# A change to a kernel

A Trainium2 kernel in raw Bass. Each change is traced through the code before it is run; then its result is given, and at the end why.

## The inputs

From the reference program:

~~~python
D_MODEL = 1024
BATCH = 1
SEQ = 512
DEPTH = 2
CHUNK = 64
N_MIXERS = 2
EPS = 1e-6
RET_HEADS = 4
RET_QK_DIM = D_MODEL // RET_HEADS
RET_V_DIM = 2 * D_MODEL // RET_HEADS
RET_QK_WIDTH = RET_HEADS * RET_QK_DIM
RET_WIDTH = RET_HEADS * RET_V_DIM
ROPE_BASE = 10000.0
ATT_HEADS = 16
ATT_HEAD_DIM = 2 * D_MODEL // ATT_HEADS
ATT_WIDTH = ATT_HEADS * ATT_HEAD_DIM
LEFT_CHUNKS = 8
BAND = (LEFT_CHUNKS + 1) * CHUNK
MAX_REL = 2 * CHUNK
N_RET_LAYERS = (DEPTH + 1) // 2
N_ATT_LAYERS = DEPTH // 2
DEPTH_2 = 1
D_MIX = 1024
GDN_HEADS = 4
GDN_HEAD_DIM = 128
GDN_WIDTH = 512
GDN_CONV = 4
GDN_CHUNK = 64
DSA_HEADS = 4
DSA_HEAD_DIM = 64
DSA_WIDTH = 256
DSA_Q_RANK = 256
DSA_KV_RANK = 128
IDX_HEADS = 4
IDX_DIM = 64
DSA_TOPK_MAX = 256
Q_BLOCK = 128
CONV_CH = 256
CONV_WIDTH = 31
MEM_LEN = 256
XA_HEADS = 4
XA_HEAD_DIM = 128
XA_WIDTH = 512
D_FF = 4 * D_MODEL
N_IN = 3 * GDN_WIDTH + GDN_WIDTH + 2 * GDN_HEADS + DSA_Q_RANK + DSA_KV_RANK + IDX_DIM + IDX_HEADS + 2 * CONV_CH
def setup_inputs(seed=0):
    out = dict(first_inputs(seed))
    for name, value in second_inputs(seed + 1).items():
        if name != "x":
            out[name + "_2"] = value
    return out
def setup_inputs(seed=0):
    import zlib
    import numpy as np
    out = dict(_drawn_inputs(seed))
    spreads = {}
    factors = {'att_q_g': 6.611,
     'att_k_g': 7.118,
     'norm_mix_2': 3.734,
     'gdn_norm_2': 8.0,
     'dsa_q_norm_2': 8.0,
     'dsa_k_norm_2': 8.0,
     'conv_dw_b_2': 6.028,
     'conv_ln_g_2': 28.724,
     'conv_ln_b_2': 22.474,
     'norm_mem_2': 8.0,
     'norm_cross_2': 8.0,
     'xa_q_norm_2': 8.0,
     'xa_k_norm_2': 8.0,
     'norm_mlp_2': 12.751}
    for name, (base, spread) in spreads.items():
        noise = np.random.default_rng([zlib.crc32(name.encode()), seed]).standard_normal(out[name].shape)
        drawn = base * np.exp(spread * noise) if base else spread * noise
        out[name] = __import__('jax').numpy.asarray(drawn.astype(out[name].dtype))
    for name, factor in factors.items():
        out[name] = (out[name] * factor).astype(out[name].dtype)
    return out
~~~

## The kernel

This version passes the check below. Parts that the changes do not touch are left out, as marked.

~~~python
from contextlib import ExitStack
import numpy as np
import concourse.bass as bass
from concourse import mybir
ALU = mybir.AluOpType
ACT = mybir.ActivationFunctionType
AX = mybir.AxisListType
F32 = mybir.dt.float32
F32R = mybir.dt.float32r
I32 = mybir.dt.int32
P = 128
D = 1024
S = 512
KT = D // P
NT = S // P
# ... lines 16 to 24 left out
MEM = 256
XH, XD = 4, 128
# ... lines 27 to 37 left out
PI_BELOW = 3.1415925
FINAL = 'mlp_out1'
DIRECT_2 = ['mem_2', 'w_in_2', 'dsa_w_qb_2', 'dsa_w_qi_2', 'dsa_w_kvb_2', 'w_out_2', 'xa_wq_2', 'xa_wkv_2', 'xa_wo_2', 'mlp_w1_2', 'mlp_w2_2']
REGION = 108 * 1024
# ... lines 42 to 48 stand in the diff
    ("c", KT), ("norm_g0", KT), ("norm_g1", KT), ("ada_b0", 3 * KT), ("ada_b1", 3 * KT),
    ("ret_gn_g", 2 * KT), ("att_q_g", 1), ("att_k_g", 1), ("norm_mix", KT), ("norm_mem", KT),
    ("norm_cross", KT), ("norm_mlp", KT), ("gdn_conv", 12 * GDN_TAPS), ("gdn_a_log", GH),
    ("gdn_dt_bias", GH), ("gdn_norm", 1), ("dsa_q_norm", 1), ("dsa_k_norm", 1),
# ... lines 53 to 62 left out
CONST = {"ident": (0, P), "causal": (P, P), "cumsum": (2 * P, P), "halves": (3 * P, 2)}
NCONST = 3 * P + 2
class Steps:
# ... lines 66 to 68 left out
    def done(self, name=None):
        self.count += 1
        if name is not None:
            self.marks[name] = (self.count, self.loop)
        return self.sem, 1
# ... lines 74 to 80 left out
    def at(self, name, i=None):
        value, loop = self.known.get(name, (1, None))
        if loop is None:
            return self.sem, value
        per, start, first = self.known["loop " + loop]
        return self.sem, (i - first) * per + value
# ... lines 87 to 91 left out
    def after(self, name, turns):
        value, loop = self.known.get(name, (1, None))
        per, start, first = self.known.get("loop " + str(loop), (0, 0, 0))
        return self.sem, (turns - 1) * per + value
def build(nc, ins, out, known):
    ctx = ExitStack()
    with ctx:
# ... lines 99 to 108 left out
        sq = sb("sq", [P, 2, S])
# ... lines 110 to 114 left out
        xT = sb("xT", [P, KT, S])
# ... lines 116 to 126 left out
        ident = const[:, 0:P]
# ... lines 128 to 133 left out
        acc = [ctx.enter_context(nc.psum_tensor(f"acc{b}", [P, S], F32)) for b in range(2)]
        sc = [ctx.enter_context(nc.psum_tensor(f"sc{b}", [P, S], F32)) for b in range(2)]
        ob = [ctx.enter_context(nc.psum_tensor(f"ob{b}", [P, S], F32)) for b in range(2)]
# ... lines 137 to 141 left out
        unit_used = sem("unit_used")
# ... lines 143 to 151 left out
        PE = Steps(sem("tensor_steps"), known.get("PE", {}))
        AC = Steps(sem("scalar_steps"), known.get("AC", {}))
        V = Steps(sem("vector_steps"), known.get("V", {}))
# ... lines 155 to 159 left out
        def at(name, shape, offset, dt=F32):
            size = 4
            for n in shape[1:]:
                size *= n
            assert offset + size <= REGION, (name, offset + size)
            return nc.alloc_sbuf_tensor_at(name, shape, dt, offset=region + offset)
# ... lines 166 to 168 left out
        W = 64 * KB
# ... lines 170 to 172 left out
        x_tok = at("x_tok", [P, NT, D], W)
# ... lines 174 to 247 left out
        mh = at("mem_high", [P, KT, MEM], 48 * KB, F32R)
        ml = at("mem_low", [P, KT, MEM], 56 * KB, F32R)
        mn = at("mem_normed", [P, KT, MEM], 56 * KB)
        xq = at("xa_q", [P, XH, S], 64 * KB)
        xk = at("xa_k", [P, XH, MEM], 72 * KB)
# ... lines 253 to 257 left out
        fscale = at("mlp_scale", [P, S], W + 16 * KB)
# ... lines 259 to 287 left out
        U = {}
# ... lines 289 to 295 left out
        def product(e, bank, u, c, rhs_high, rhs_low, start=True, stop=True, k1=KT, inputs=None, late=None, hook=None):
            s = c % RING
            e.wait_ge(split_done, u + 1)
            for k in range(k1):
                if inputs is not None:
                    e.wait_ge(*V.at(f"{inputs}h{k}"))
                if late is not None and late[0] == k:
                    e.wait_ge(*late[1])
                e.matmul(bank[:, :], wh[:, s, k, :], rhs_high(k), start=(start and k == 0), stop=False)
                e.matmul(bank[:, :], wh[:, s, k, :], rhs_low(k), start=False, stop=False)
                last = e.matmul(bank[:, :], wl[:, s, k, :], rhs_high(k), start=False,
                                stop=(stop and k == k1 - 1))
                if k == k1 - 1:
                    last.then_inc(unit_used, 1)
                if hook is not None:
                    hook(k)
        def feat(e, bank, u, c, inputs=None):
            product(e, bank, u, c, lambda k: hh[:, k, :], lambda k: hl[:, k, :], inputs=inputs)
        def pair(e, u, c, inputs=None, free=None, high=None, low=None, hooks={}):
            high, low = (hh, hl) if high is None else (high, low)
            order = [(0, 0), (0, 1)]
            for k in range(KT):
                order += [(1, k)] + ([(0, k + 2)] if k + 2 < KT else [])
            for n, (b, k) in enumerate(order):
                s = (c + b) % RING
                if n in hooks:
                    hooks[n]()
                if k == 0:
                    e.wait_ge(split_done, u + b + 1)
                    if free is not None:
                        e.wait_ge(*free[b])
                if b == 0 and inputs is not None:
                    e.wait_ge(*V.at(f"{inputs}h{k}"))
                e.matmul(acc[b][:, :], wh[:, s, k, :], high[:, k, :], start=(k == 0), stop=False)
                e.matmul(acc[b][:, :], wh[:, s, k, :], low[:, k, :], start=False, stop=False)
                last = e.matmul(acc[b][:, :], wl[:, s, k, :], high[:, k, :], start=False, stop=(k == KT - 1))
                if k == KT - 1:
                    last.then_inc(unit_used, 1)
        def tok(e, u, c, tag, free, lh=hh, ll=hl, tiles=NT, between=None, banks=acc):
            s = c % RING
            assert s % 2 == 0
            e.wait_ge(split_done, u + 2)
            for t in range(tiles):
                if t % 2 == 0:
                    e.wait_ge(*free[t // 2])
                o = banks[t // 2][:, (t % 2) * 256:(t % 2 + 1) * 256].rearrange("p (a n) -> p a n", a=2)
                for k in range(KT):
                    h, l = lh[:, k, t * P:(t + 1) * P], ll[:, k, t * P:(t + 1) * P]
                    e.matmul(o, h, wh[:, s:s + 2, k, :], start=(k == 0), stop=False)
                    e.matmul(o, h, wl[:, s:s + 2, k, :], start=False, stop=False)
                    last = e.matmul(o, l, wh[:, s:s + 2, k, :], start=False, stop=(k == KT - 1))
                if t == tiles - 1:
                    last.then_inc(unit_used, 2)
                elif t % 2 == 1:
                    last.then_inc(*PE.done(tag))
                if between is not None and t in between:
                    between[t]()
        def columns(e, x, c0, start, stop, name=None, n=NT, parts=P, of=None):
            for t in range(n):
                last = e.matmul(st[:, c0 + t:c0 + t + 1], x[:, t * P:(t + 1) * P],
                                (ones if of is None else of)[0:parts, 0:1],
                                start=(start is True or (start == "first" and t == 0)),
                                stop=(stop is True or (stop == "last" and t == n - 1)))
            if name is not None:
                last.then_inc(*PE.done(name))
        def step(e, ins, steps, name=None):
            ins.then_inc(*steps.done(name))
            e.wait_ge(*steps.last())
# ... lines 364 to 376 left out
        def spread(e, name, n=NT, c0=0, bank=None):
            for t in range(n):
                last = e.transpose((bc if bank is None else bank)[:, t * P:(t + 1) * P],
                                   rs[:, 0, c0 + t:c0 + t + 1].to_broadcast([P, P]), ident)
            last.then_inc(*PE.done(name))
        def squares(e, tag, ready, xin=None, n=S):
            for k in range(KT):
# ... lines 384 to 386 left out
                e.activation(sq[:, k % 2, 0:n], (xT if xin is None else xin)[:, k, :], ACT.Square)\
                 .then_inc(*AC.done(f"{tag}sq{k}"))
        def square_sums(e, tag, nt=NT):
            for k in range(KT):
                e.wait_ge(*AC.at(f"{tag}sq{k}"))
                columns(e, sq[:, k % 2, :], 0, "first" if k == 0 else False,
                        "last" if k == KT - 1 else False, f"{tag}cols{k}", n=nt)
        def stream_sums(e, tag, ready):
            e.wait_ge(*ready)
            columns(e, dg, 0, "first", "last", f"{tag}cols{KT - 1}")
# ... lines 397 to 402 left out
        def norm_vector(e, tag, g, bias=None, xin=None, normed=None, hhi=None, hlo=None, n=S):
            xin, normed, hhi, hlo = (xT, hn, hh, hl) if xin is None else (xin, normed, hhi, hlo)
# ... lines 405 to 429 left out
        def out_squares(e, tag, turns, tiles, before=None):
            with e.Fori(0, turns) as i:
# ... lines 432 to 434 left out
                for b in range(tiles):
                    e.wait_ge(*V.at(f"{tag}x{b}", i))
                    e.activation(sq[:, b % 2, :].unsqueeze(1), xT[:, bass.ds(i * tiles + b, 1), :], ACT.Square)\
# ... lines 438 to 443 left out
        def flat_high(e, tag, name, j, g):
            e.wait_ge(*V.at(f"{name}x{j}"))
            e.activation(hh[:, j, :], xT[:, j, :], ACT.Copy, scale=sm(g, j, 1)).then_inc(*AC.done(f"{tag}hi{j}"))
        def flat_add(e, name, j):
            e.wait_ge(unit_used, U[name] + j + 1)
            e.tensor_tensor(xT[:, j, :], acc[j % 2][:, :], xT[:, j, :], ALU.add).then_inc(*V.done(f"{name}x{j}"))
        def flat_low(e, tag, j, g):
            e.wait_ge(*AC.at(f"{tag}hi{j}"))
            e.scalar_tensor_tensor(out=hl[:, j, :], in0=xT[:, j, :], scalar=sm(g, j, 1), in1=hh[:, j, :].bitcast(F32),
                                   op0=ALU.mult, op1=ALU.subtract).then_inc(*V.done(f"{tag}h{j}"))
        def out_tensor(e, tag, free, ready, gaps=None, between=None):
            c = U[tag]
            def turn(i):
                for half in range(2):
                    for b in range(2):
                        if half == 0:
# ... lines 460 to 466 stand in the diff
                        if gaps is not None and half == 0 and isinstance(i, int) and i == 0:
                            gaps[b]()
            if between is not None:
                for i in range(KT // 2):
                    turn(i)
                return
            turn(0)
            with e.Fori(1, KT // 2) as i:
                turn(i)
        def out_vector(e, tag, gate, between=None, sums=True):
# ... lines 477 to 479 left out
            with e.Fori(0, KT // 2) as i:
                V.enter(tag, i)
                for b in range(2):
                    x = xT[:, bass.ds(i * 2 + b, 1), :]
                    p = acc[b][:, :].unsqueeze(1)
                    e.wait_ge(unit_used, c + i * 4 + b + 3)
# ... lines 486 to 509 left out
        def _(e):
# ... lines 511 to 515 left out
            for t in range(NT):
                e.dma_start(x_tok[:, t, :], ins["x"][0, t * P:(t + 1) * P, :]).then_inc(x_in[t], 16)
            def load_ada0(n):
                part, k0 = ADA_PART[n]
                for j in range(KT // 2):
                    e.dma_start(ada_w0[n][:, 2 * j:2 * j + 2, :],
                                rows(ins["ada_w"][0], 2 * j, 2 * j + 2, part * D + k0 * P, S)).then_inc(ada_in[n][j], 16)
            load_ada0(0)
            load_ada0(1)
            w = ins["ret_w_in"][0]
# ... lines 526 to 539 left out
            for k in range(KT):
                e.dma_start(ada_g0[:, k, :], ins["ada_w"][0, k * P:(k + 1) * P, 2 * D:3 * D]).then_inc(gate_in[k], 16)
# ... lines 542 to 550 left out
            load_out("ret_out", ins["ret_w_out"][0])
            w1 = ins["att_w_in"][0]
# ... lines 553 to 556 left out
            load_out("att_out", ins["att_w_out"][0])
            wm = ins["w_in_2"][0]
            for p, (name, j) in enumerate(MIX):
                u = U["mix"] + p
                if name == "small":
                    load(u, u, 0, rows(ins["w_small"], 0, KT, 0))
                else:
                    c0 = MIX_COLUMN[name] + j * P
                    load(u, u, 0, wm[:, c0:c0 + P].rearrange("(k p) n -> p k n", p=P))
            def load_flat(name, w, k1, turns):
                with e.Fori(0, turns) as i:
                    for j in range(4):
# ... lines 569 to 576 stand in the diff
                load_flat(f"mlp_in{half}", w, KT, 4)
                load_out(f"mlp_out{half}", ins["mlp_w2_2"][0], 16 * half)
            PARTS = [(0, 2), (2, 4), (4, 6), (6, 7), (7, 8)]
            for k0, k1 in PARTS:
                e.wait_ge(*AC.at(f"outc{k1 - 1}"))
                e.dma_start(out.rearrange("b (t p) d -> p (b t) d", p=P)[:, :, k0 * P:k1 * P],
                            x_tok[:, :, k0 * P:k1 * P]).then_inc(out_done, 16)
            e.wait_ge(out_done, 16 * len(PARTS))
        @block.gpsimd
        def _(e):
            def split(s, turn, k1=KT):
                u = turn * RING + s
                e.wait_ge(raw_full[s], turn * 16 + 16)
                if not isinstance(turn, int):
                    e.wait_ge(unit_used, u - RING + 1)
# ... lines 592 to 594 left out
                for k0 in range(0, k1, KT // 2):
                    low = e.tensor_tensor(wl[:, s, k0:k0 + KT // 2, :], raw[:, s, k0:k0 + KT // 2, :],
# ... lines 597 to 605 left out
            split_turns(1, U["mix"] // RING)
            def split_high(u):
                s = u % RING
                e.wait_ge(raw_full[s], u // RING * 16 + 16)
                e.wait_ge(unit_used, u - RING + 1)
                e.sem_inc(slot_free, 1)
                e.tensor_scalar(wh[:, s, :, :], raw[:, s, :, :], 1.0, 1.0, ALU.mult, ALU.mult).then_inc(high_done, 1)
            def split_low(u, half):
                s, k0 = u % RING, half * KT // 2
                e.wait_ge(high_done, u + 1)
                low = e.tensor_tensor(wl[:, s, k0:k0 + KT // 2, :], raw[:, s, k0:k0 + KT // 2, :],
# ... lines 617 to 626 left out
            for p in range(len(MIX)):
                split_high(U["mix"] + p)
                split_low(U["mix"] + p, 0)
                split_low(U["mix"] + p, 1)
                if p >= 12:
                    add_taps(p - 12)
            def every(x):
                return x.unsqueeze(1).to_broadcast([P, GH, P])
# ... lines 635 to 638 left out
            def first_inverse(t):
                e.tensor_tensor(gTT[:, t, :, :], every(ident), gM0[t // 2][:, t % 2, :, :], ALU.subtract)\
# ... lines 641 to 646 left out
            e.wait_ge(unit_used, U["mix"] + len(MIX))
            first_inverse(0)
            for n in range(SLOTS):
# ... lines 650 to 656 left out
                if 4 <= n < 16:
                    u = U["mix_out"] + (n - 4) // 3
# ... lines 659 to 662 left out
            split_turns(U["mix_out"] // RING + 1, U["xa_out"] // RING)
            split_turns(U["xa_out"] // RING, U["mlp_in0"] // RING, XH)
            split_turns(U["mlp_in0"] // RING, total_units // RING)
        @block.scalar
        def _(e):
            count_from(e, AC)
            e.dma_start(small[:, :], ins["small"]).then_inc(small_in, 16)
            e.dma_start(const[:, :], ins["const"]).then_inc(const_in, 16)
            e.dma_start(pos[:, :], ins["positions"].to_broadcast([P, S])).then_inc(pos_in, 16)
            e.wait_ge(small_in, 16)
            e.activation(cond[:, 1, :], sm("c"), ACT.Tanh, scale=0.5).then_inc(*AC.done("cond_tanh"))
            def x_out(t, half):
                n = 2 * t + half
                e.wait_ge(*PE.at(f"x{n}"))
                e.activation(xT[:, 4 * half:4 * half + 4, t * P:(t + 1) * P],
                             ob[half][:, :].rearrange("p (k n) -> p k n", k=4), ACT.Copy).then_inc(*AC.done(f"x{n}"))
            for t in range(NT):
# ... lines 680 to 682 left out
                e.activation(sq[:, :, :].rearrange("p a n -> p (a n)"), x_tok[:, t, :], ACT.Square,
# ... lines 684 to 686 left out
            e.dma_start(dec[:, :], ins["decay"][0]).then_inc(decay_in, 16)
            e.dma_start(glev[:, :, :], ins["levels"].rearrange("p (l n) -> p l n", l=LEVELS)).then_inc(levels_in, 16)
# ... lines 689 to 697 left out
            with e.Fori(0, RH) as i:
# ... lines 699 to 701 left out
                for j, dst in enumerate((q_[:, 0, :], q_[:, 1, :], k_[:, 0, :], k_[:, 1, :])):
                    e.wait_ge(unit_used, c + j + 1)
                    e.activation(dst, (acc + ob)[j][:, :], ACT.Copy).then_inc(*AC.done(f"r_qk{j}"))
                for n in range(2):
                    for b in range(2):
                        if b == 0:
                            e.wait_ge(*PE.at(f"r_v{n}", i))
                        else:
                            e.wait_ge(unit_used, c + 6 + 2 * n)
# ... lines 711 to 713 left out
                def gate(n):
                    e.wait_ge(unit_used, c + 9 + n)
# ... lines 716 to 718 left out
                for n in range(4):
# ... lines 720 to 722 left out
                    e.activation(sq[:, n % 2, :], ob[n % 2][:, :], ACT.Square).then_inc(*AC.done(f"r_sq{n}"))
# ... lines 724 to 734 left out
            e.wait_ge(*V.after("r_yl3", RH))
            e.wait_ge(decay_in, 16 * (RH + 1))
            def load_ada1(k):
                if k >= 2:
                    e.wait_ge(*V.at(f"ada1sum{k - 2}"))
                e.dma_start(ada_w1[:, k % 2, :], ins["ada_w"][1, k * P:(k + 1) * P, :]).then_inc(ada1_in[k % 2], 16)
            def ret_out_square(n):
# ... lines 742 to 744 left out
                e.activation(sq[:, n % 2, :], xT[:, n, :], ACT.Square).then_inc(*AC.done(f"ret_outsq{n}"))
# ... lines 746 to 762 left out
            def att_evict(i, t, j):
                c = U["att"] + i * 8
                dst = (aq, ak)[j // 2][:, j % 2, :]
                e.wait_ge(unit_used, c + j + 1)
                if j >= 2:
                    e.wait_ge(*PE.at(f"{t}cols{j - 2}", i))
                e.activation(sq[:, j % 2, :], acc[j % 2][:, :], ACT.Square).then_inc(*AC.done(f"{t}sq{j}"))
# ... lines 770 to 787 left out
            def att_value(i, t, b):
                c = U["att"] + i * 8
                e.wait_ge(*(PE.at(f"{t}v", i) if b == 0 else (unit_used, c + 6)))
# ... lines 791 to 794 left out
            def att_gate(i, t, h):
                e.wait_ge(unit_used, U["att"] + i * 8 + 7 + h)
# ... lines 797 to 838 left out
            for n in range(KT):
# ... lines 840 to 842 left out
                e.activation(sq[:, n % 2, :], xT[:, n, :], ACT.Square).then_inc(*AC.done(f"att_outsq{n}"))
                e.activation(ph[:, n, :], xT[:, n, :], ACT.Copy, scale=sm("norm_mix", n, 1)).then_inc(*AC.done(f"nphi{n}"))
            e.dma_start(wqb[:, :, :], ins["dsa_w_qb_2"][0].rearrange("(k p) n -> p k n", p=P)).then_inc(dsa_w_in, 16)
            e.dma_start(wqi[:, :, :], ins["dsa_w_qi_2"][0].rearrange("(k p) n -> p k n", p=P)).then_inc(dsa_w_in, 16)
# ... lines 847 to 849 left out
            def mix_evict(p):
                name, j = MIX[p]
                x = acc[p % 2]
                e.wait_ge(*(V.at(f"nms{p}") if p < 2 else (unit_used, U["mix"] + p + 1)))
# ... lines 854 to 891 left out
            def gdn_square(i):
# ... lines 893 to 895 left out
                e.activation(gsq[:, i % 2, :], gqkv[:, FEATURE[name] + h, :], ACT.Square).then_inc(*AC.done(f"g_sq{i}"))
# ... lines 897 to 913 left out
            for p in range(len(MIX)):
# ... lines 915 to 917 left out
                if p == 1:
                    for k in range(3, KT):
                        mix_high(k)
                    for a, b in ((0, 0), (DD, 0), (2 * DD, DD)):
                        e.dma_start(wkvb[:, a:a + DD], ins["dsa_w_kvb_2"][0][:, b:b + DD]).then_inc(dsa_w_in, 16)
                if p == 6:
                    e.wait_ge(*V.at("pads"))
                    for j in range(2):
# ... lines 926 to 928 left out
                        e.activation(dsq[:, j, :], ob[j][:, :], ACT.Square).then_inc(*AC.done(f"d_sq{j}"))
# ... lines 930 to 940 left out
                if p == 8:
# ... lines 942 to 944 left out
                    e.activation(dsq[:, 0, :], bc[:, :], ACT.Square).then_inc(*AC.done("d_sq2"))
# ... lines 946 to 981 left out
                if p == 11:
                    e.wait_ge(*V.at("c_centered1"))
                    for j in range(2):
                        e.activation(csq[:, j, :], co[:, j, :], ACT.Square).then_inc(*AC.done(f"c_sq{j}"))
# ... lines 986 to 1056 left out
            for t in range(NT):
# ... lines 1058 to 1062 left out
                e.activation(sq[:, t % 2, :].rearrange("p (h n) -> p h n", h=GH), heads(ob[t % 2]), ACT.Square)\
# ... lines 1064 to 1068 left out
            e.dma_start(m_tok[:, :, :], ins["mem_2"].rearrange("b (t p) d -> p (b t) d", p=P)).then_inc(mem_in, 16)
            def memory_out(k):
                e.wait_ge(*PE.at(f"m{k}"))
                e.activation(mT[:, k, :], ob[k % 2][:, 0:MEM], ACT.Copy).then_inc(*AC.done(f"m{k}"))
            e.wait_ge(mem_in, 16)
            for n in range(2):
                if n:
                    e.wait_ge(*AC.at("nkss0"))
                e.activation(msq[:, :], m_tok[:, n, :], ACT.Square, accum_out=tc[:, n, 0:1]).then_inc(*AC.done(f"nkss{n}"))
            def memory_high(k):
                e.wait_ge(*V.at(f"nkt{k}"))
                e.activation(mh[:, k, :], mn[:, k, :], ACT.Copy).then_inc(*AC.done(f"nkhi{k}"))
            for j in range(KT):
                flat_high(e, "nx", "mix_out", j, "norm_cross")
                if j >= 2:
                    e.wait_ge(*V.at(f"mix_outss{j - 2}"))
                e.activation(sq[:, j % 2, :], xT[:, j, :], ACT.Square).then_inc(*AC.done(f"mix_outsq{j}"))
                if 1 <= j <= 4:
                    memory_out(2 * j - 2)
                    memory_out(2 * j - 1)
                if 3 <= j <= 4:
# ... lines 1090 to 1101 stand in the diff
                e.wait_ge(unit_used, U["xa_q"] + 1 + h)
                e.wait_ge(*PE.at(f"x_cols{h - 2 if h >= 2 else h + 6}"))
                e.activation(sq[:, h % 2, :], acc[h % 2][:, :], ACT.Square).then_inc(*AC.done(f"x_sq{h}"))
                e.activation(xq[:, h, :], acc[h % 2][:, :], ACT.Copy, scale=qk_gain[:, 2:3]).then_inc(*AC.done(f"x_q{h}"))
            def cross_exp(h):
                e.wait_ge(*V.at(f"x_nm{h}"))
                for t in range(NT):
                    r = 4 * h + t
                    e.activation(xS[:, h, t, :], xS[:, h, t, :], ACT.Exp, bias=amax[:, 0, r:r + 1],
                                 accum_out=amax[:, 1, r:r + 1]).then_inc(*AC.done(f"x_exp{h}{t}"))
            cross_query(0)
            cross_query(1)
# ... lines 1114 to 1121 stand in the diff
                    e.activation(xP[:, h % 2, n, :], bankx[n][:, :], ACT.Copy).then_inc(*AC.done(f"x_ptc{h}{n}"))
                e.wait_ge(*PE.at(f"x_o{h}"))
                e.activation(Mh[:, h, :], ob[h % 2][:, :], ACT.Copy).then_inc(*AC.done(f"x_hi{h}"))
            for j in range(KT):
                flat_high(e, "nf", "xa_out", j, "norm_mlp")
                e.activation(fsq[:, j, :], xT[:, j, :], ACT.Square).then_inc(*AC.done(f"nfsq{j}"))
            for half in range(2):
                if half:
                    e.wait_ge(*PE.at("nfbc"))
                    e.activation(fscale[:, :], bc[:, :], ACT.Copy).then_inc(*AC.done("nfscale"))
                    e.wait_ge(unit_used, U["mlp_out0"] + 16)
                with e.Fori(0, 4) as i:
                    AC.enter(f"mlp{half}_scalar", i)
                    for j in range(4):
                        b = j % 2
                        e.wait_ge(unit_used, U[f"mlp_in{half}"] + j + 1 + i * 4)
                        e.wait_ge(*(V.at(f"f{half}yl{j + 2}", i - 1) if j < 2 else V.at(f"f{half}yl{j - 2}", i)))
                        e.activation(sq[:, b, :], acc[b][:, :], ACT.Relu).then_inc(*AC.done(f"f{half}r{j}"))
                        e.wait_ge(*V.at(f"f{half}y{j}", i))
                        e.activation(Yh[:, bass.ds(i * 4 + j, 1), :], sq[:, b, :].unsqueeze(1), ACT.Copy)\
                         .then_inc(*AC.done(f"f{half}yh{j}"))
# ... lines 1143 to 1149 stand in the diff
            count_from(e, PE)
            e.wait_ge(const_in, 16)
            for t in range(NT):
                e.wait_ge(x_in[t], 16)
                for half in range(2):
                    if t >= 1:
                        e.wait_ge(*AC.at(f"x{2 * t + half - 2}"))
                    for k in range(4):
                        last = e.transpose(ob[half][:, k * P:(k + 1) * P],
                                           x_tok[:, t, (4 * half + k) * P:(4 * half + k + 1) * P], ident)
# ... lines 1160 to 1174 left out
            with e.Fori(0, RH) as i:
                PE.enter("ret_tensor", i)
                c = U["ret"] + i * 12
                pair(e, c, U["ret"], "n0", [V.at(f"r_g{j + 2}", i - 1) for j in range(2)])
# ... lines 1179 to 1181 left out
                tok(e, c + 4, U["ret"] + 4, "r_v0", [AC.at("r_qk0", i), AC.at("r_qk1", i)])
                tok(e, c + 6, U["ret"] + 6, "r_v1", [AC.at("r_v00", i), AC.at("r_v01", i)])
# ... lines 1184 to 1195 left out
                for n in range(4):
# ... lines 1197 to 1202 left out
                    if n >= 1:
                        e.wait_ge(*AC.at(f"r_sq{n - 1}", i))
                        columns(e, sq[:, (n - 1) % 2, :], 0, "first" if n == 1 else False, False, f"r_cols{n - 1}")
# ... lines 1206 to 1208 left out
                columns(e, sq[:, 1, :], 0, False, "last", "r_cols3")
# ... lines 1210 to 1216 left out
            ready = [V.after("r_yl3", RH // 2), V.after("r_yl3", RH)]
            free = [V.after("r_g2", RH), V.after("r_g3", RH)]
# ... lines 1219 to 1224 left out
            for n in range(0, KT, 2):
                for half in range(2):
                    for b in range(2):
# ... lines 1228 to 1236 left out
                        product(e, acc[b], u, u, lambda k: Yh[:, 8 * half + k, :], lambda k: Yl[:, 8 * half + k, :],
# ... lines 1238 to 1240 left out
            columns(e, dg, 0, "first", False)
            e.wait_ge(*AC.at(f"ret_outsq{KT - 1}"))
            columns(e, sq[:, 1, :], 0, False, "last", f"n1cols{KT - 1}")
# ... lines 1244 to 1680 left out
            def mix_out_half(j, k0):
                u = U["mix_out"] + j
# ... lines 1683 to 1689 left out
                if k0 == 0:
                    last.then_inc(unit_used, 1)
# ... lines 1692 to 1700 left out
            def out_flat(name, ready, k1, between=None):
                e.wait_ge(*ready)
                for j in range(KT):
                    if j >= 2:
                        e.wait_ge(*V.at(f"{name}x{j - 2}"))
                    if name == "mix_out" and j < 2:
                        mix_out_half(j, 0)
                    else:
                        product(e, acc[j % 2], U[name] + j, U[name] + j, lambda k: Mh[:, k, :], lambda k: Ml[:, k, :], k1=k1)
                    if between is not None and j:
                        between(j - 1)
            def memory_turned(k):
# ... lines 1713 to 1716 left out
                for t in range(2):
                    last = e.transpose(ob[k % 2][:, t * P:(t + 1) * P], m_tok[:, t, k * P:(k + 1) * P], ident)
                last.then_inc(*PE.done(f"m{k}"))
            def memory_steps(j):
                if j < 4:
                    memory_turned(2 * j)
                    memory_turned(2 * j + 1)
                if j == 3:
# ... lines 1725 to 1737 stand in the diff
                last.then_inc(unit_used, 1)
# ... lines 1739 to 1749 stand in the diff
            columns(e, dg, 24, True, True, "nxcols")
            for h in range(2):
                e.wait_ge(*AC.at(f"x_sq{h}"))
                columns(e, sq[:, h, :], 4 * h, True, True, f"x_cols{h}")
            def cross_scores(h):
                if h == 0:
                    e.wait_ge(*V.at(f"x_kn{XH - 1}"))
                for n in range(2):
                    if h:
                        e.wait_ge(*V.at(f"x_s{h - 1}{n}"))
                    for t in range(2 * n, 2 * n + 2):
                        last = e.matmul(sc[n][:, (t % 2) * MEM:(t % 2 + 1) * MEM], xq[:, h, t * P:(t + 1) * P],
                                        xk[:, h, :], start=True, stop=True)
                    last.then_inc(*PE.done(f"x_sc{h}{n}"))
            for h in range(2):
                e.wait_ge(*AC.at(f"x_q{h}"))
                feat(e, acc[h], U["xa_q"] + 2 + h, U["xa_q"] + 2 + h)
                cross_scores(h)
# ... lines 1768 to 1779 stand in the diff
                    for t in range(NT):
                        last = e.transpose(bankx[n][:, t * P:(t + 1) * P], xS[:, h, t, n * P:(n + 1) * P], ident)
                    last.then_inc(*PE.done(f"x_pt{h}{n}"))
# ... lines 1783 to 1788 left out
                last.then_inc(*PE.done(f"x_o{h}"))
            out_flat("xa_out", V.at("x_lo3"), 4)
            def turned(k):
                e.wait_ge(*V.at(f"{FINAL}x{k % 2}", k // 2))
# ... lines 1793 to 1799 stand in the diff
                    turned(2 * i - 2 + b)
                if i == KT // 2 - 1 and half == 1 and b == 1 and k == 3:
# ... lines 1802 to 1809 stand in the diff
                    for j in range(2, 4):
                        e.wait_ge(*AC.at(f"f{half}r{j - 2}", i))
                        feat(e, acc[j % 2], c + j + i * 4, c + j)
                    PE.leave(4)
# ... lines 1814 to 1820 stand in the diff
            turned(KT - 1)
        @block.vector
        def _(e):
            count_from(e, V)
# ... lines 1825 to 1854 left out
            def ada_part(n):
# ... lines 1856 to 1858 left out
                step(e, e.tensor_tensor(picked, sc[n % 2][:, :].rearrange("p (k n) -> p k n", k=4),
                                        ident.unsqueeze(1).to_broadcast([P, 4, P]), ALU.mult), V)
# ... lines 1861 to 1866 left out
            def normed(k):
                e.scalar_tensor_tensor(out=hn[:, k, :], in0=xT[:, k, :], scalar=gain[:, 0, k:k + 1], in1=bc[:, :],
# ... lines 1869 to 1892 left out
            with e.Fori(0, RH) as i:
# ... lines 1894 to 1921 left out
                def rest(n):
                    e.wait_ge(*AC.at(f"r_yh{n}", i))
                    e.tensor_tensor(Yl[:, bass.ds(i * 4 + n, 1), :], o_[n].unsqueeze(1),
# ... lines 1925 to 1945 left out
            def ret_out_add(n):
                e.wait_ge(unit_used, U["ret_out"] + n // 2 * 4 + n % 2 + 3)
# ... lines 1948 to 2057 left out
            def att_out_add(n):
                e.wait_ge(unit_used, U["att_out"] + n // 2 * 4 + n % 2 + 3)
# ... lines 2060 to 2086 left out
            def mix_scaled(p):
                e.wait_ge(*V.at("nmscale"))
                e.wait_ge(unit_used, U["mix"] + p + 1)
# ... lines 2090 to 2289 left out
            e.wait_ge(unit_used, U["mix"] + len(MIX))
# ... lines 2291 to 2419 left out
            def memory_normed(k):
                e.scalar_tensor_tensor(out=mn[:, k, :], in0=mT[:, k, :], scalar=sm("norm_mem", k, 1), in1=bc[:, 0:MEM],
                                       op0=ALU.mult, op1=ALU.mult).then_inc(*V.done(f"nkt{k}"))
            def memory_low(k):
                e.wait_ge(*AC.at(f"nkhi{k}"))
                e.tensor_tensor(ml[:, k, :], mn[:, k, :], mh[:, k, :].bitcast(F32), ALU.subtract).then_inc(*V.done(f"nkh{k}"))
            for j in range(KT):
                flat_add(e, "mix_out", j)
                flat_low(e, "nx", j, "norm_cross")
# ... lines 2429 to 2442 left out
            e.wait_ge(*PE.at("x_cols7"))
            step(e, e.tensor_scalar(rs[:, 1, 16:24], st[:, 16:24], 1.0 / XD, EPS, ALU.mult, ALU.add), V)
            roots(e, 16, 8, "xk_root")
            for h in range(XH):
                e.wait_ge(*PE.at(f"x_bc{h}"))
                e.tensor_tensor(xk[:, h, :], xk[:, h, :], (bc, ob[0], ob[1], sc[1])[h][:, 0:MEM], ALU.mult)\
                 .then_inc(*V.done(f"x_kn{h}"))
            def query_roots(n):
# ... lines 2451 to 2455 left out
                step(e, e.scalar_tensor_tensor(out=rs[:, 1, a:a + 8].rearrange("p (h t) -> p h t", h=2),
                                               in0=st[:, a:a + 8].rearrange("p (h t) -> p h t", h=2), scalar=1.0 / XD,
                                               in1=rs[:, 2, 24:24 + NT].unsqueeze(1).to_broadcast([P, 2, NT]),
                                               op0=ALU.mult, op1=ALU.add), V, f"x_qr{n}")
                roots(e, a, 8, None)
                step(e, e.tensor_scalar(rs[:, 0, a:a + 8], rs[:, 0, a:a + 8], XD ** -0.5, None, ALU.mult), V)
            def cross_softmax(h):
                for t in range(NT):
                    e.wait_ge(*PE.at(f"x_sc{h}{t // 2}"))
                    r = 4 * h + t
                    e.tensor_scalar(xS[:, h, t, :], sc[t // 2][:, (t % 2) * MEM:(t % 2 + 1) * MEM],
# ... lines 2467 to 2480 left out
            for h in range(XH):
# ... lines 2482 to 2487 left out
                if h < XH - 2:
# ... lines 2489 to 2491 left out
            cross_low(XH - 1)
            for j in range(KT):
                flat_add(e, "xa_out", j)
# ... lines 2495 to 2502 left out
            def mlp_out(half):
                c = U[f"mlp_out{half}"]
                with e.Fori(0, KT // 2) as i:
                    V.enter(f"mlp_out{half}", i)
# ... lines 2507 to 2514 stand in the diff
                    V.enter(f"mlp{half}_vector", i)
                    for j in range(4):
                        x = sq[:, j % 2, :]
# ... lines 2518 to 2521 left out
                        e.tensor_tensor(Yl[:, y, :], x.unsqueeze(1), Yh[:, y, :].bitcast(F32), ALU.subtract)\
# ... lines 2523 to 2530 left out
                mlp_out(half)
    return {"PE": (PE.marks), "AC": AC.marks, "V": V.marks, "G": G.marks, "VG": VG.marks}
def constants():
# ... lines 2534 to 2539 left out
    put("ident", i == j)
# ... lines 2541 to 2586 left out
def program(nc, given):
    ins = {name: nc.dram_tensor(f"in_{name}", list(v.shape), mybir.dt.from_np(v.dtype), kind="ExternalInput").ap()
           for name, v in given.items()}
    out = nc.dram_tensor("out", [1, S, D], F32, kind="ExternalOutput").ap()
    return ins, out
def kernel(**inputs):
# ... lines 2593 to 2597 left out
    for _ in range(2):
        nc = bacc.Bacc("TRN2", target_bir_lowering=False, num_devices=1, dynamic_dma_scratch_size=1024)
        ins, out = program(nc, given)
        known = build(nc, ins, out, known)
    r = run_bass_kernel_spmd(nc, [{f"in_{name}": v for name, v in given.items()}], core_ids=[0])
    return r.results[0]["out"]
~~~

## The check

Each version is built for the chip and then run in the instruction-level simulator with its race detector on. The run must end, and the outputs must be finite and agree with the reference within bounds. A version can fail by a data race, a semaphore race, a deadlock, NaN or inf, wrong values, a read of memory that it has not written, or a refusal by the build. The simulator fills memory that was never written with NaN and refuses most reads of bytes that still belong to an earlier tile.

## Change 1, to the kernel above

~~~diff
--- before.py
+++ after.py
@@ -42,7 +42,7 @@
 ROW = S * 4
 UNITS = [
     ("ret", RH * 12), ("ret_out", 16), ("att", AH // 2 * 8), ("att_out", 16),
-    ("mix", 24), ("mix_out", 8), ("xa_kv", 8), ("xa_q", 4), ("xa_out", 8),
+    ("mix", 24), ("mix_out", 8), ("xa_k", 4), ("xa_q", 4), ("xa_v", 4), ("xa_out", 8),
     ("mlp_in0", 16), ("mlp_out0", 16), ("mlp_in1", 16), ("mlp_out1", 16),
 ]
 SMALL_WIDTHS = [
@@ -460,7 +460,7 @@
                             e.wait_ge(*(free[b] if isinstance(i, int) and i == 0 else V.at(f"{tag}x{b}", i - 1)))
                         if b == 0 and isinstance(i, int) and i == 0:
                             e.wait_ge(*ready[half])
-                        product(e, acc[b], c + i * 4 + 2 * half + b, c + 2 * half + b,
+                        product(e, ob[b], c + i * 4 + 2 * half + b, c + 2 * half + b,
                                 lambda k: Yh[:, 8 * half + k, :], lambda k: Yl[:, 8 * half + k, :],
                                 start=(half == 0), stop=(half == 1),
                                 hook=None if between is None else lambda k: between(i, half, b, k))
@@ -569,8 +569,9 @@
                         c = U[name] + j
                         load(c + i * 4, c, i, rows(w, 0, k1, (i * 4 + j) * P), k1=k1)
             load_flat("mix_out", ins["w_out_2"][0], KT, 2)
-            load_flat("xa_kv", ins["xa_wkv_2"][0], KT, 2)
+            load_flat("xa_k", ins["xa_wkv_2"][0], KT, 1)
             load_flat("xa_q", ins["xa_wq_2"][0], KT, 1)
+            load_flat("xa_v", ins["xa_wkv_2"][0][:, XH * XD:], KT, 1)
             load_flat("xa_out", ins["xa_wo_2"][0], 4, 2)
             for half in range(2):
                 w = ins["mlp_w1_2"][0][:, half * 2048:(half + 1) * 2048]
@@ -1090,12 +1091,12 @@
                     for k in range(4 * (j - 3), 4 * (j - 2)):
                         memory_high(k)
             for h in range(XH):
-                e.wait_ge(unit_used, U["xa_kv"] + 1 + h)
+                e.wait_ge(unit_used, U["xa_k"] + 1 + h)
                 e.wait_ge(*(PE.at(f"x_cols{h + 2}") if h >= 2 else V.at(f"mix_outss{KT - 2 + h}")))
-                e.activation(sq[:, h % 2, 0:MEM], acc[h % 2][:, 0:MEM], ACT.Square).then_inc(*AC.done(f"x_sq{h + 4}"))
-                e.activation(xk[:, h, :], acc[h % 2][:, 0:MEM], ACT.Copy).then_inc(*AC.done(f"x_k{h}"))
-            for j in range(2):
-                e.wait_ge(unit_used, U["xa_kv"] + 6 + 2 * j)
+                e.activation(sq[:, h % 2, 0:MEM], ob[h % 2][:, 0:MEM], ACT.Square).then_inc(*AC.done(f"x_sq{h + 4}"))
+                e.activation(xk[:, h, :], ob[h % 2][:, 0:MEM], ACT.Copy).then_inc(*AC.done(f"x_k{h}"))
+            def cross_values(j):
+                e.wait_ge(unit_used, U["xa_v"] + 2 + 2 * j)
                 e.activation(xv[:, :, j * 256:(j + 1) * 256], acc[j][:, :].rearrange("p (t n) -> p t n", t=2),
                              ACT.Copy).then_inc(*AC.done(f"x_v{j}"))
             def cross_query(h):
@@ -1114,8 +1115,11 @@
             cross_query(2)
             cross_exp(0)
             cross_query(3)
+            cross_exp(1)
+            cross_values(0)
+            cross_values(1)
             for h in range(XH):
-                if h < XH - 1:
+                if 1 <= h < XH - 1:
                     cross_exp(h + 1)
                 for n in range(2):
                     e.wait_ge(*PE.at(f"x_pt{h}{n}"))
@@ -1143,7 +1147,7 @@
                     AC.leave(4)
             for k in range(KT):
                 e.wait_ge(*PE.at(f"out{k}"))
-                e.activation(x_tok[:, :, k * P:(k + 1) * P], ob[k % 2][:, :].rearrange("p (t n) -> p t n", t=NT),
+                e.activation(x_tok[:, :, k * P:(k + 1) * P], acc[k % 2][:, :].rearrange("p (t n) -> p t n", t=NT),
                              ACT.Copy).then_inc(*AC.done(f"outc{k}"))
         @block.tensor
         def _(e):
@@ -1725,13 +1729,13 @@
                     norm_spread(e, "nk", 2)
             out_flat("mix_out", V.at(f"g_lo{GH - 1}"), KT, memory_steps)
             for h in range(XH):
-                u = U["xa_kv"] + h
-                e.wait_ge(*(V.at(f"mix_outx{KT - 2 + h}") if h < 2 else AC.at(f"x_k{h - 2}")))
+                u = U["xa_k"] + h
+                e.wait_ge(*AC.at(f"m{KT - 2 + h}" if h < 2 else f"x_k{h - 2}"))
                 e.wait_ge(split_done, u + 1)
                 for k in range(KT):
                     if h == 0:
                         e.wait_ge(*V.at(f"nkh{k}"))
-                    o = acc[h % 2][:, 0:MEM]
+                    o = ob[h % 2][:, 0:MEM]
                     e.matmul(o, wh[:, u % RING, k, :], mh[:, k, :], start=(k == 0), stop=False)
                     e.matmul(o, wh[:, u % RING, k, :], ml[:, k, :], start=False, stop=False)
                     last = e.matmul(o, wl[:, u % RING, k, :], mh[:, k, :], start=False, stop=(k == KT - 1))
@@ -1739,11 +1743,11 @@
                 if h:
                     e.wait_ge(*AC.at(f"x_sq{h + 3}"))
                     columns(e, sq[:, (h - 1) % 2, :], 16 + 2 * (h - 1), True, True, f"x_cols{h + 3}", n=2)
-            tok(e, U["xa_kv"] + 4, U["xa_kv"] + 4, "", [AC.at("x_k2")], mh, ml, 2, banks=acc[0:1])
-            e.wait_ge(*AC.at("x_sq7"))
-            columns(e, sq[:, 1, :], 22, True, True, "x_cols7", n=2)
-            tok(e, U["xa_kv"] + 6, U["xa_kv"] + 6, "", [AC.at("x_k3")], mh, ml, 2, banks=acc[1:2])
-            pair(e, U["xa_q"], U["xa_q"], "nx", [AC.at("x_v0"), AC.at("x_v1")])
+            def last_key_sums():
+                e.wait_ge(*AC.at("x_sq7"))
+                columns(e, sq[:, 1, :], 22, True, True, "x_cols7", n=2)
+            pair(e, U["xa_q"], U["xa_q"], "nx", [V.at(f"mix_outx{KT - 2 + b}") for b in range(2)],
+                 hooks={4: last_key_sums})
             e.wait_ge(*V.at("xk_root"))
             for h in range(XH):
                 spread(e, f"x_bc{h}", 2, c0=16 + 2 * h, bank=(bc, ob[0], ob[1], sc[1])[h])
@@ -1768,12 +1772,16 @@
                 e.wait_ge(*V.at("x_qr0"))
                 e.wait_ge(*AC.at(f"x_sq{h + 2}"))
                 columns(e, sq[:, h, :], 4 * h + 8, True, True, f"x_cols{h + 2}")
-            e.wait_ge(*AC.at("x_q2"))
-            e.wait_ge(*AC.at("x_q3"))
+            tok(e, U["xa_v"], U["xa_v"], "", [AC.at("x_q2")], mh, ml, 2, banks=acc[0:1])
+            cross_scores(2)
+            tok(e, U["xa_v"] + 2, U["xa_v"] + 2, "", [AC.at("x_q3")], mh, ml, 2, banks=acc[1:2])
             for h in range(XH):
-                if h < XH - 2:
-                    cross_scores(h + 2)
+                if h == 1:
+                    cross_scores(3)
                 e.wait_ge(*V.at(f"x_norm{h}"))
+                if h == 0:
+                    e.wait_ge(*AC.at("x_v0"))
+                    e.wait_ge(*AC.at("x_v1"))
                 for n in range(2):
                     if h:
                         e.wait_ge(*AC.at(f"x_ptc{h - 1}{n}"))
@@ -1793,7 +1801,7 @@
                 if k >= 2:
                     e.wait_ge(*AC.at(f"outc{k - 2}"))
                 for t in range(NT):
-                    last = e.transpose(ob[k % 2][:, t * P:(t + 1) * P], xT[:, k, t * P:(t + 1) * P], ident)
+                    last = e.transpose(acc[k % 2][:, t * P:(t + 1) * P], xT[:, k, t * P:(t + 1) * P], ident)
                 last.then_inc(*PE.done(f"out{k}"))
             def final_turned(i, half, b, k):
                 if i and half == 0 and k == 3:
@@ -1802,8 +1810,6 @@
                     turned(KT - 2)
             for half in range(2):
                 c = U[f"mlp_in{half}"]
-                if half:
-                    e.wait_ge(*V.after("mlp_out0x1", KT // 2))
                 with e.Fori(0, 4) as i:
                     PE.enter(f"mlp_in{half}", i)
                     pair(e, c + i * 4, c, "nf" if half == 0 else None, [AC.at(f"f{half}r{j + 2}", i - 1) for j in range(2)])
@@ -1814,7 +1820,7 @@
                 if half == 0:
                     e.wait_ge(*V.at("nfss"))
                     columns(e, dg, 0, "first", "last", "nfcols")
-                out_tensor(e, f"mlp_out{half}", [AC.after(f"f{half}r{b + 2}", 4) for b in range(2)],
+                out_tensor(e, f"mlp_out{half}", [V.after(f"mlp_out0x{b}", KT // 2) if half else V.at("x_lo3") for b in range(2)],
                            [V.after(f"f{half}yl3", 2), V.after(f"f{half}yl3", 4)],
                            None if half else [lambda: None, lambda: norm_spread(e, "nf")],
                            final_turned if half else None)
@@ -2507,8 +2513,8 @@
                     for b in range(2):
                         x = xT[:, bass.ds(i * 2 + b, 1), :]
                         e.wait_ge(unit_used, c + i * 4 + b + 3)
-                        step(e, e.tensor_tensor(acc[b][:, :], acc[b][:, :], fscale[:, :], ALU.mult), V)
-                        e.tensor_tensor(x, acc[b][:, :].unsqueeze(1), x, ALU.add).then_inc(*V.done(f"mlp_out{half}x{b}"))
+                        step(e, e.tensor_tensor(ob[b][:, :], ob[b][:, :], fscale[:, :], ALU.mult), V)
+                        e.tensor_tensor(x, ob[b][:, :].unsqueeze(1), x, ALU.add).then_inc(*V.done(f"mlp_out{half}x{b}"))
                     V.leave(KT // 2)
             for half in range(2):
                 with e.Fori(0, 4) as i:
~~~

### Trace

1. Hunks in order.
 - UNITS: `xa_kv` 8 becomes `xa_k` 4, `xa_q` 4, `xa_v` 4.
 - `out_tensor`: products go to `ob[b]` instead of `acc[b]`.
 - Loads: `xa_k`, `xa_q`, then `xa_v` from columns 512 on.
 - Scalar: key square and copy read `ob[h % 2]`; values become `cross_values`, run after `cross_exp(1)`; `cross_exp` calls move; final copies read `acc`.
 - Tensor: keys go to `ob` behind `m6`/`m7` and `x_k{h-2}`; both value `tok` calls move behind the queries; `x_sq7` sums become hook 4 of `pair`; `pair` waits for `mix_outx6/7`.
 - Tensor: `cross_scores(2)` moves; waits on `x_v0`/`x_v1` enter at h=0.
 - `turned` writes `acc`; a wait before `mlp_in1` goes; `out_tensor` gets new `free` waits.
 - Vector: `mlp_out` works in `ob`.

2. Unit numbers. The sums are ret 48, ret_out 16, att 64, att_out 16, mix 24, mix_out 8, giving `xa_k` = 176, `xa_q` = 180, `xa_v` = 184, `xa_out` = 188. Before, `xa_out` was also 176+8+4 = 188, so the split turn bounds hold. Loads run 176..187 in the order the tensor queue consumes: keys 176-179, pair 180-181, feat 182-183, tok 184-185 and 186-187. `cross_values(j)` waits for 186 and 188, which are exactly the counts after each tok's increment of 2. The even-slot assert holds for an even ring. The value columns begin at XH*XD = 512, where key units 0..3 used to end.

3. Do the keys enter a free `ob`? `ob[0]` and `ob[1]` were last read by `memory_out(6)` and `memory_out(7)`. `AC.at("m6")` and `AC.at("m7")` cover those. Keys 2 and 3 wait for `x_k0` and `x_k1`, which close both scalar reads of the bank.

4. Does the hook deadlock? `x_sq7` needs `unit_used` 180 and `x_cols5`. The key loop issues x_cols4, 5, 6 at h=1, 2, 3 and the fourth key increments to 180, all before `pair`. The hook therefore gets its count. The pair's `acc` was last read by vector `mix_outx6/7`, and `free` names both.

5. Who frees `ob` before the spreads? `spread(e, f"x_bc{h}", ...)` uses banks `(bc, ob[0], ob[1], sc[1])`, so `x_bc1` writes `ob[0]` and `x_bc2` writes `ob[1]`. The last scalar reads of these are `x_k2` (`ob[0]`) and `x_k3` (`ob[1]`). The only gate ahead is `e.wait_ge(*V.at("xk_root"))`. Its chain is xk_root, then `x_cols7`, then the tensor wait `AC.at("x_sq7")`.
 On the scalar queue the h=3 trip issues `.then_inc(*AC.done("x_sq7"))`, count N, and then the copy `xk[:, 3, :]` from `ob[1]`, count N+1. Waiting for N proves x_k2 complete (count N-1) but not x_k3. `ob[0]` is closed; `ob[1]` is not.

6. Can another wait reach N+1 before `x_bc2`? The tensor waits between are `mix_outx6/7`, `split_done`, `nxh0..7` and `x_sq7`. The `nxh` chain rests on `nxhi7`, issued before the key loop on the scalar queue. `split_done` comes from the Pool side, whose printed waits are on loads, `unit_used` and its own `high_done`. The first tensor wait beyond N+1 is `AC.at("x_sq0")`, which stands after all four spreads and the `nxcols` sums. Vector lines 2429-2442 and the body of `roots` are left out; no printed line supplies the edge.

7. Which waits did the removed block carry? The old tok at `xa_kv` + 6 had `[AC.at("x_k3")]` and the old pair waited for `x_v0` and `x_v1`, both later than x_k3. They ordered x_k3 before everything following. The vector engine leaned on this too: `x_kn3` waits only for `PE.at("x_bc3")`, then reads and rewrites `xk[:, 3, :]`, which x_k3 writes. With those waits gone, that SBUF read-after-write across engines is also open on the printed lines.
 The Trainium skill's PSUM page asks that engines be semaphore-guarded by bank and quadrant, and says a TensorE write against a ScalarE read there is a collision. `x_bc2` covers all 128 partitions of `ob[1]`, so a guard is required. In time the copy would normally finish during the remaining pair matmuls, yet timing is not an ordering.

8. Values part. Tok 0 writes `acc[0]` after `x_q2`; tok 1 writes `acc[1]` after `x_q3`; both are the last scalar reads. `cross_scores(2)` waits for `x_s10` and `x_s11`, which need `x_sc1`, already issued. `cross_exp(1)` before `cross_values` depends on vector `x_nm1`, which does not need the values on any printed line. The tensor waits for `x_v0` and `x_v1` at h=0 cover `xv` before `x_o0`. `mh` and `ml` (48-64 KiB) now live longer; the offsets of `xS`, `xP` and `xv` are left out, so overlap there stays undecided.

9. MLP part. `out_tensor` half 0 waits for `x_lo3`, after `x_hi3` read `ob[1]`. Half 1 waits for the last `mlp_out0x{b}`. The dropped wait before `mlp_in1` guarded `acc` against vector reads, which now touch `ob`. Does the first pair of `mlp_in1` still follow the Relu reads? At i=0 the waits are base+5-8 = base-3 and base+7-8 = base-1; with `nfscale` as base, these are yh2 and yh3 of the last half-0 turn, past r2 and r3. `turned(0)` writes `acc[0]` at i=1, after `ready[1]` = the fourth `f1yl3`, past all Relu reads. This part closes.

10. Weighing. Deadlock, unit counts and value columns close. What remains open is x_k3: the scalar read of `ob[1]` against the `x_bc2` transposes, and its write of `xk` head 3 against `x_kn3`. The `ob[1]` conflict comes first. Values would likely be right in simulated time, but a detector of unordered accesses should report it. The forecast is a data race, with the omitted vector lines as the main doubt.

Verdict before the run: it fails with a data race (chance of passing: 17 in 100).

### Result

The version failed with a data race.

~~~text
PsumBankConflict: PSUM bank conflict (core 0): PE WRITE(ob1) and the earlier Activation READ(ob1) both use PSUM bank 5, partitions 0-31, and nothing orders them: the earlier instruction is Activation instruction #759 and engine PE is only synchronized with Activation instructions through #758.
Prior Instruction I-2688 : ACT Activation out=[dt.float32@xa_k_142_set+768:[[1024, 128], [1, 256]]] in=[dt.float32@ob1_set:[[512, 128], [1, 256]], 0, 1, 0] func=ActivationFunctionType.Copy  update:S[scalar_steps]++1
Current Instruction I-7383 :  PE Matmult out=[dt.float32@ob1_set:[[512, 128], [1, 128]]] in=[dt.float32@const_set:[[386, 128], [1, 128]], dt.float32@rs_set+20:[[168, 128], [0, 128]]] start_tensor_calc=True stop_tensor_calc=True is_transpose=True tile_size=(128, 128) tile_position=(0, 0) 
~~~

## Trying a fix

Steps 5 to 7 found this. Activation #759 is `x_k3`: its output `xa_k+768` is head 3; #758 is `x_sq7`. I-7383 is a transpose of `x_bc2` into `ob[1]`. The tensor queue needs `x_k3` before the spreads, which also orders `x_kn3` through `x_bc3`.

~~~diff
--- before.py
+++ after.py
@@ -1750,4 +1750,5 @@
                  hooks={4: last_key_sums})
             e.wait_ge(*V.at("xk_root"))
+            e.wait_ge(*AC.at("x_k3"))
             for h in range(XH):
                 spread(e, f"x_bc{h}", 2, c0=16 + 2 * h, bank=(bc, ob[0], ob[1], sc[1])[h])
~~~

The new wait stands before all four spreads, so the scalar read of `ob[1]` precedes `x_bc2`, and the write of `xk` head 3 precedes `x_kn3`. It adds no increment and no deadlock: `x_k3` needs only key units already issued and `x_cols5`. The remaining doubt is a hidden fault: `mh` and `ml` live longer, and the offsets of `xS`, `xP` and `xv` are left out. A pass is likely. Chance of passing: 85 in 100.

The patched version passed the check.

The run confirms that the added wait gives the missing order and that no second fault shows in the check; the patched version was not run on a chip. It cures the fault and keeps the change. A wait placed just before `x_bc2` (not run) would leave `x_bc0` and `x_bc1` free of it.

## Why change 1 failed

By the Trainium skill's PSUM page, accesses of two engines to one bank and quadrant need an order. A wait for a count proves nothing about a later count. Before the change, the keys sat in `acc` and the waits on `x_k3`, `x_v0` and `x_v1` stood before the spreads.

The page makes an actual overlap a hardware error with wrong data. Here the copy has no wait of its own and 36 pair matmuls follow the hook before the spreads, so an overlap on a chip looks unlikely, but nothing forbids it (not run).

The trace in hindsight. The forecast of a data race was right. Step 5 decided it, and it holds: the tensor queue's wait stops one count short of the copy. The first result settles step 6's doubt: no left-out line gave the tensor queue the edge to `x_k3` before `x_bc2`.

Step 7's second suspicion, `x_kn3` against the write of `xk` head 3, was not reported, and left-out vector lines could bear on it. The patched version closes it through the tensor queue, since `x_bc3` now follows the `x_k3` wait. Step 8's overlap question rested on left-out offsets; the passing run reported nothing there. Step 9's use of `x_lo3` also rested on left-out lines.

To carry over. When a PSUM result moves to another bank, or waits go with a moved block, find the next writer of the bank and check that a wait before it, direct or through another engine, covers the last read of that bank, not merely the first of two reads issued back to back.
